# A change to a kernel

A Trainium2 kernel in Tile. Each change is traced through the code before it is run; then its result is given, and at the end why.

## The inputs

From the reference program:

~~~python
D_MODEL = 2048
BATCH = 1
SEQ = 256
DEPTH = 1
N_HEADS = 16
QK_NOPE_DIM = 128
ROPE_DIM = 64
V_HEAD_DIM = 128
Q_LORA_RANK = 512
KV_LORA_RANK = 512
MLA_WIDTH = N_HEADS * V_HEAD_DIM
CONV_WIDTH = D_MODEL
CONV_K = 3
ROPE_THETA = 10000.0
RMS_EPS = 1e-6
BLOCK_Q = 128
IN_SPLIT = [
    Q_LORA_RANK,
    KV_LORA_RANK,
    ROPE_DIM,
    MLA_WIDTH,
    CONV_WIDTH,
    CONV_WIDTH,
    CONV_WIDTH,
    CONV_WIDTH,
    D_MODEL,
    D_MODEL,
]
IN_TOTAL = sum(IN_SPLIT)
kernel_name = "hybrid_mla_shortconv_gated_merge"
_drawn_inputs = setup_inputs
def setup_inputs(seed: int = 0) -> dict:
    key = jax.random.key(seed)
    ks = jax.random.split(key, 16)
    f32 = jnp.float32
    def w(k, shape, fan_in):
        return jax.random.normal(k, shape, f32) * (fan_in ** -0.5)
    def gain(k, n):
        return 1.0 + 0.02 * jax.random.normal(k, (n,), f32)
    x = jax.random.normal(ks[0], (BATCH, SEQ, D_MODEL), f32)
    start = jax.random.randint(ks[1], (BATCH, 1), 0, 1024, dtype=jnp.int32)
    positions = start + jnp.arange(SEQ, dtype=jnp.int32)[None, :]
    return {
        "x": x,
        "positions": positions,
        "pre_norm_g": gain(ks[2], D_MODEL),
        "w_in": w(ks[3], (D_MODEL, IN_TOTAL), D_MODEL),
        "q_a_norm_g": gain(ks[4], Q_LORA_RANK),
        "w_q_b": w(ks[5], (Q_LORA_RANK, N_HEADS * (QK_NOPE_DIM + ROPE_DIM)), Q_LORA_RANK),
        "kv_a_norm_g": gain(ks[6], KV_LORA_RANK),
        "w_kv_b": w(ks[7], (KV_LORA_RANK, N_HEADS * (QK_NOPE_DIM + V_HEAD_DIM)), KV_LORA_RANK),
        "conv_w": w(ks[8], (CONV_K, CONV_WIDTH), CONV_K),
        "w_o_mla": w(ks[9], (MLA_WIDTH, D_MODEL), MLA_WIDTH),
        "w_o_conv": w(ks[10], (CONV_WIDTH, D_MODEL), CONV_WIDTH),
        "w_out": w(ks[11], (D_MODEL, D_MODEL), D_MODEL),
        "post_norm_g": gain(ks[12], D_MODEL),
    }
def setup_inputs(seed=0):
    import zlib
    import numpy as np
    out = dict(_drawn_inputs(seed))
    spreads = {}
    factors = {'q_a_norm_g': 8.0, 'kv_a_norm_g': 8.0, 'post_norm_g': 4.103}
    for name, (base, spread) in spreads.items():
        noise = np.random.default_rng([zlib.crc32(name.encode()), seed]).standard_normal(out[name].shape)
        drawn = base * np.exp(spread * noise) if base else spread * noise
        out[name] = __import__('jax').numpy.asarray(drawn.astype(out[name].dtype))
    for name, factor in factors.items():
        out[name] = (out[name] * factor).astype(out[name].dtype)
    return out
~~~

## The kernel

This version passes the check below.

~~~python
import math
from contextlib import ExitStack
import numpy as np
import concourse.bass as bass
import concourse.tile as tile
from concourse import mybir
from concourse._compat import with_exitstack
from concourse.masks import make_causal_mask, make_identity
F32 = mybir.dt.float32
F32R = mybir.dt.float32r
I32 = mybir.dt.int32
AF = mybir.ActivationFunctionType
ALU = mybir.AluOpType
PSUM = bass.MemoryType.PSUM
P = 128
S = 256
NT = S // P
D = 2048
KD = D // P
H = 16
DN = 128
DR = 64
DV = 128
R = 512
KR = R // P
HG = 2
NG = H // HG
HV = 4
NV = H // HV
EPS = 1e-6
SCALE = 1.0 / math.sqrt(DN + DR)
MASKED = -3e38
UNIT = 2048
LINE = 32
HALF = UNIT // 2
SQ = S // 4
XW = S + R
PV = {}
_at = 0
for _name, _n in (
    ("pre_g", KD), ("q_g", KR), ("kv_g", KR),
    ("freq", 1), ("sign", 1),
):
    PV[_name] = (_at, _n)
    _at += _n
PV_N = _at
def _two_pi():
    from fractions import Fraction
    return Fraction("6.28318530717958647692528676655900576839433879875021164195")
def _parts_exact(bits, n):
    from fractions import Fraction
    x = _two_pi()
    out = []
    for _ in range(n):
        e = math.frexp(float(x))[1]
        q = Fraction(2) ** (e - bits)
        c = (x / q).__floor__() * q
        out.append(float(c))
        x -= c
    return out
FINE = _parts_exact(9, 7)
COARSE = _parts_exact(16, 3)
_terms = [(2.0**29 * c, 0, c) for c in FINE] + [(2.0**14 * c, 1, c) for c in FINE]
TERMS = [(w, c) for m, w, c in sorted(_terms, reverse=True) if m > 2.0**-29]
@with_exitstack
def tile_layer(ctx: ExitStack, tc: tile.TileContext, xw, x, pos, pvec, post_g, wc, wz, wcv, wkr, wqk, wqr, wv, cwr, wsq, out):
    nc = tc.nc
    def matmul(*a, **kw):
        return tc.keep_in_program_order(nc.tensor.matmul(*a, **kw))
    def transpose(*a):
        return tc.keep_in_program_order(nc.tensor.transpose(*a))
    const = ctx.enter_context(tc.tile_pool(name="const", bufs=1))
    top = ctx.enter_context(tc.tile_pool(name="top", bufs=1, side="right"))
    ssq = top.tile([P, NT, LINE // 2], F32, name="ssq")
    part = top.tile([P, LINE], F32, name="part")[:, :NT]
    row_s = [top.tile([P, LINE], F32, name=f"fss{t}")[:, :1] for t in range(NT)]
    row_r = [top.tile([P, LINE], F32, name=f"frr{t}")[:, :1] for t in range(NT)]
    top.tile([P, 184], F32, name="top_pad")
    wpool = ctx.enter_context(tc.tile_pool(name="wpool", bufs=1))
    psum = ctx.enter_context(tc.tile_pool(name="psum", bufs=1, space=PSUM))
    dram = ctx.enter_context(tc.tile_pool(name="dram", bufs=1, space=bass.MemoryType.DRAM))
    plan = []
    def add(ap, width=UNIT):
        plan.append((ap, width))
        return len(plan) - 1
    u_qa = [add(xw[i], 2 * XW) for i in range(KD // 2)]
    u_ckv = [add(wc[k]) for k in range(4)]
    u_kr = add(wkr, HALF)
    u_gate, u_head, u_grp = [[0] * 4 for _ in range(NV)], [[0] * 4 for _ in range(H)], {}
    made = {h: [] for h in range(H)}
    for h in range(H):
        g, second = divmod(h, HG)
        if g + 1 < NG:
            made[h].append(("a" if second else "r", g + 1))
    first = [("a", 0), ("r", 0), ("v", 0)]
    order = []
    for h in range(H):
        if h % HV == 0:
            order += [("z", 4 * (h // HV) + i) for i in range(3)]
            order += [("v", h // HV)] if h else []
            order += [("z", 4 * (h // HV) + 3)]
        order += (first if h == 0 else []) + [(h, 0), (h, 1), (h, 2)] + made[h] + [(h, 3)]
    for i, j in order:
        if i == "z":
            u_gate[j // 4][j % 4] = add(wz[j // 4, j % 4])
        elif i in ("a", "r", "v"):
            u_grp[i, j] = add({"a": wqk, "r": wqr, "v": wv}[i][j], R if i == "r" else UNIT)
        else:
            u_head[i][j] = add(wcv[i, j])
    u_d = [[[add(wsq[n, c, k]) for k in range(4)] for n in range(4)] for c in range(4)]
    out_order = [(c, k) for c in range(2) for k in range(3)] + [(0, 3), (1, 3)]
    out_order += [(c, k) for c in (2, 3) for k in range(4)]
    u_out = {ck: add(wsq[4, ck[0], ck[1]]) for ck in out_order}
    raws, splits, early = {}, {}, {}
    done = {"raw": 0, "split": 0}
    def load_raw(i):
        ap, w = plan[i]
        t = early.get(i)
        if t is None:
            t = wpool.tile([P, UNIT], F32, name=f"raw{i}", tag="raw", bufs=3)
        cuts = {0: (S, XW, 2 * XW), 1: (0, XW, 2 * XW), 2: (0, XW, 2 * XW)}.get(i, (0, w))
        for a, b in zip(cuts[:-1], cuts[1:]):
            nc.sync.dma_start(out=t[:, a:b], in_=ap[:, a:b])
        raws[i] = t
        if i == u_ckv[1]:
            tc.keep_in_program_order(nc.sync.dma_start(out=x_tok, in_=x))
    def split_unit(i):
        t, w = raws.pop(i), plan[i][1]
        parts = []
        if i == u_kr:
            t = t[:, :w].rearrange("p (k c) -> p k c", k=KD)
            for h in range(2):
                both = wpool.tile([P, HALF], F32R, name=f"whi{i}_{h}", tag="whi", bufs=5)
                both = both[:, :].rearrange("p (k j c) -> p k j c", k=KD // 2, j=2)
                ks = slice(h * KD // 2, (h + 1) * KD // 2)
                split_act(both[:, :, 0], both[:, :, 1], t[:, ks])
                parts.append(both.rearrange("p k j c -> p k (j c)"))
            splits[i] = parts
            return
        if i <= u_qa[-1]:
            hi, lo = (wpool.tile([P, HALF], F32R, name=f"{o}{i}", tag=o, bufs=5) for o in ("whi", "wlo"))
            for j in range(2):
                k, o = 2 * i + j, j * XW
                src = x_first if k == 0 else t[:, o : o + S]
                split_scaled(x_both, src, k)
                split_act(hi[:, j * R : (j + 1) * R], lo[:, j * R : (j + 1) * R], t[:, o + S : o + XW], True)
            splits[i] = [(hi, lo)]
            return
        for h in range(0, w, HALF):
            n = min(HALF, w - h)
            if u_out[3, 0] <= i < u_out[3, 3]:
                hi, lo = (op.tile([P, HALF], F32R, name=f"w{o}{i}_{h}") for o in ("hi", "lo"))
            else:
                hi = wpool.tile([P, HALF], F32R, name=f"whi{i}_{h}", tag="whi", bufs=5)
                lo = wpool.tile([P, HALF], F32R, name=f"wlo{i}_{h}", tag="wlo", bufs=5)
            split_act(hi[:, :n], lo[:, :n], t[:, h : h + n])
            parts.append((hi, lo))
        splits[i] = parts
    def ahead(i, raw=3, split=1):
        while done["raw"] < min(i + raw, len(plan)):
            load_raw(done["raw"])
            done["raw"] += 1
        while done["split"] < min(i + 1 + split, len(plan)):
            while done["raw"] <= done["split"]:
                load_raw(done["raw"])
                done["raw"] += 1
            split_unit(done["split"])
            done["split"] += 1
    def take(i):
        ahead(i)
        parts = splits.pop(i)
        def piece(j, n):
            o = j * n
            h, o = o // HALF, o % HALF
            return parts[h][0][:, o : o + n], parts[h][1][:, o : o + n]
        return piece
    def bank(name, tag="mm", bufs=4):
        return psum.tile([P, 512], F32, name=name, tag=tag, bufs=bufs)
    def product(ps, a, b, first, last):
        (ah, al), (bh, bl) = a, b
        matmul(ps, ah, bh, start=first, stop=False)
        matmul(ps, ah, bl, start=False, stop=False)
        matmul(ps, al, bh, start=False, stop=last)
    def halves(blocks):
        for ps, w, both, first, _ in blocks:
            matmul(ps[:, :], w[0], both, start=first, stop=False)
        for ps, w, both, _, last in blocks:
            matmul(ps[:, :S], w[1], both[:, :S], start=False, stop=last)
    def split_act(hi, lo, src, keep=False):
        a = nc.scalar.activation(hi, src, AF.Copy)
        b = nc.vector.tensor_tensor(lo, src, hi.bitcast(F32), op=ALU.subtract)
        if keep:
            tc.keep_in_program_order(a)
            tc.keep_in_program_order(b)
    pv = const.tile([P, -(-PV_N // LINE) * LINE + S], F32, name="pv")
    nc.scalar.dma_start(out=pv[:, :], in_=pvec)
    x_first = pv[:, -(-PV_N // LINE) * LINE :]
    def col(name, k=0):
        o, _ = PV[name]
        return pv[:, o + k : o + k + 1]
    ident = const.tile([P, P], F32, name="ident")
    make_identity(nc, ident[:, :])
    ones = const.tile([P, P], F32, name="ones")
    nc.gpsimd.memset(ones[:, :], 1.0)
    mhalf = const.tile([P, 1], F32, name="mhalf")
    nc.gpsimd.memset(mhalf[:, :], -0.5)
    hpi = const.tile([P, 1], F32, name="hpi")
    nc.gpsimd.memset(hpi[:, :], math.pi / 2)
    warm = const.tile([P, 1], F32, name="warm")
    nc.scalar.activation(warm[:, :], mhalf[:, :], AF.Sigmoid)
    idle = bank("idle", tag="st", bufs=1)
    for _ in range(9):
        matmul(idle[:, :P], ones[:, :], ones[:, :], start=True, stop=True)
    const.tile([P, LINE - 8 + 112], F32, name="const_pad")
    cos_t = const.tile([P, S], F32, name="cos_t")
    sin_t = const.tile([P, S], F32, name="sin_t")
    r_x = const.tile([P, S], F32, name="r_x")
    r_both = const.tile([P, LINE], F32, name="r_both")
    r_col, r_sq = r_both[:, :NT], r_both[:, NT : 2 * NT]
    main = ctx.enter_context(ExitStack())
    hp = main.enter_context(tc.tile_pool(name="hp", bufs=1))
    x_both = hp.tile([P, KD, 2 * S], F32R, name="x_both")
    fstack = main.enter_context(ExitStack())
    fp = fstack.enter_context(tc.tile_pool(name="fp", bufs=1, side="right"))
    at_f = fp.tile([P, H, S], F32, name="at_f")
    cv_f = fp.tile([P, KD, S], F32, name="cv_f")
    bstack = main.enter_context(ExitStack())
    bp = bstack.enter_context(tc.tile_pool(name="bp", bufs=1, side="right"))
    qa = bp.tile([P, KR, 2 * S], F32R, name="qa")
    ckv = bp.tile([P, KR, 2 * S], F32R, name="ckv")
    kr = bp.tile([P, 2, S], F32R, name="kr")
    mask = bp.tile([P, 3 * P], F32, name="mask")
    nc.gpsimd.memset(mask[:, :], 0.0)
    for o in (0, 2 * P):
        make_causal_mask(nc, mask[:, o : o + P], mask_val=MASKED)
    lat_f = {n: at_f[:, 4 * i : 4 * i + 4, :].rearrange("p (t k) s -> p t (k s)", t=NT) for i, n in enumerate(("qa", "ckv"))}
    kr_f, kr_g = at_f[:, 8, :], at_f[:, 9, :]
    x_tok = cv_f[:, :, :].rearrange("p (t k) s -> p t (k s)", t=NT)
    n = 2 * XW // S
    for i, area in enumerate((cv_f[:, :n, :], cv_f[:, n : 2 * n, :], at_f[:, H - n :, :])):
        early[u_qa[3 + i]] = area.rearrange("p k s -> p (k s)")
    def temp(name, shape=(P, S), dt=F32, bufs=2, tag=None):
        tag, n = tag or name.rstrip("0123456789_"), shape[-1]
        if n % LINE == 0:
            return bp.tile(list(shape), dt, name=name, tag=tag, bufs=bufs)
        return bp.tile([P, -(-n // LINE) * LINE], dt, name=name, tag=tag, bufs=bufs)[:, :n]
    def turned(src, via, n):
        via = via[:, : P * n]
        v = via.rearrange("p (q k x) -> p q k x", q=4, k=n)
        nc.vector.transpose(v.rearrange("p q k x -> p k q x"), src)
        far = dram.tile([P, P * n], F32, name="far", tag=f"far{n}", bufs=4)
        def go():
            f = far[:, :].rearrange("(q y) (i m) -> i y q m", q=4, i=4)
            for i in range(4):
                m = via[32 * i : 32 * i + 32, :].rearrange("y (q m) -> y q m", q=4)
                tc.keep_in_program_order(nc.gpsimd.dma_start(out=f[i], in_=m))
        def come(dst):
            tc.keep_in_program_order(nc.gpsimd.dma_start(out=dst, in_=far[:, :]))
        return go, come
    def by_rows(t, n):
        return t.rearrange("p (i k x) -> p k i x", i=4, k=n)
    def quarters(t):
        return t.rearrange("p k (i x) -> p k i x", i=4)
    def split_scaled(dst, src, k):
        if k == 0:
            a = nc.vector.tensor_scalar(dst[:, k, :S], src, col("pre_g", k), None, op0=ALU.mult)
        else:
            a = nc.scalar.activation(dst[:, k, :S], src, AF.Copy, scale=col("pre_g", k))
        tc.keep_in_program_order(a)
        tc.keep_in_program_order(
            nc.vector.scalar_tensor_tensor(
                dst[:, k, S:], src, col("pre_g", k), dst[:, k, :S].bitcast(F32), op0=ALU.mult, op1=ALU.subtract
            )
        )
    def squares(name, chunks):
        ss = temp(f"ss_{name}", (P, NT), tag="rms_s")
        for t, (src, junk) in enumerate(chunks):
            a = nc.scalar.activation(junk, src, AF.Square, accum_out=ss[:, t : t + 1])
            if name == "x":
                tc.keep_in_program_order(a)
        return ss
    def inverse_root(r, v):
        tc.keep_in_program_order(
            nc.gpsimd.tensor_tensor(r, v, mhalf[:, :].to_broadcast([P, NT]), op=ALU.pow)
        )
    def input_norm():
        ss = squares("x", [(x_tok[:, t, :], x_tok[:, t, :]) for t in range(NT)])
        v = temp("v_x", (P, NT), tag="rms_v")
        nc.vector.tensor_scalar(v[:, :], ss[:, :], 1.0 / D, EPS, op0=ALU.mult, op1=ALU.add)
        inverse_root(r_col[:, :], v[:, :])
        nc.vector.tensor_tensor(r_sq[:, :], r_col[:, :], r_col[:, :], op=ALU.mult)
        dgs = []
        for t in range(NT):
            dg = temp(f"dg{t}", (P, P), tag=f"rms_d{t}", bufs=1)
            nc.vector.tensor_scalar(dg[:, :], ident[:, :], r_col[:, t : t + 1], None, op0=ALU.mult)
            dgs.append(dg)
        return dgs
    def input_rows(dgs):
        rb = bank("rb", tag="st", bufs=1)
        for t in range(NT):
            matmul(rb[:, t * P : (t + 1) * P], ones[:, :], dgs[t][:, :], start=True, stop=True)
        nc.scalar.activation(r_x[:, :], rb[:, :S], AF.Copy)
    def whole(dst, ps):
        t = temp("half")
        nc.scalar.activation(t[:, :], ps[:, S:], AF.Copy)
        nc.vector.tensor_tensor(dst, ps[:, :S], t[:, :], op=ALU.add)
    def rows(dst):
        nc.vector.tensor_tensor(dst, dst, r_x[:, :], op=ALU.mult)
    def tables():
        pi = temp("ta_i", (P, SQ), I32, 1)
        for q in range(4):
            nc.gpsimd.dma_start(
                out=pi[32 * q : 32 * q + 32, :], in_=pos[:, SQ * q : SQ * (q + 1)].to_broadcast([32, SQ])
            )
        y, n1, n2, r = (temp(f"ta_{n}", (P, SQ), bufs=1) for n in "ymnr")
        def scale(*a, **kw):
            tc.keep_in_program_order(nc.gpsimd.tensor_scalar(*a, **kw))
        def minus(*a):
            tc.keep_in_program_order(nc.gpsimd.tensor_tensor(*a, op=ALU.subtract))
        tc.keep_in_program_order(nc.gpsimd.tensor_copy(y[:, :], pi[:, :]))
        scale(r[:, :], y[:, :], col("freq"), None, op0=ALU.mult)
        def less(r, n, c):
            scale(y[:, :], n[:, :], c, None, op0=ALU.mult)
            minus(r[:, :], r[:, :], y[:, :])
        inv = 1.0 / (2.0 * math.pi)
        big, small = 1.5 * 2.0**38, 1.5 * 2.0**23
        scale(y[:, :], r[:, :], inv, None, op0=ALU.mult)
        scale(n1[:, :], y[:, :], big, big, op0=ALU.add, op1=ALU.subtract)
        minus(n2[:, :], y[:, :], n1[:, :])
        scale(n2[:, :], n2[:, :], small, small, op0=ALU.add, op1=ALU.subtract)
        for w, c in TERMS:
            less(r, (n1, n2)[w], c)
        scale(n1[:, :], r[:, :], inv, small, op0=ALU.mult, op1=ALU.add)
        scale(n1[:, :], n1[:, :], small, None, op0=ALU.subtract)
        for c in COARSE:
            less(r, n1, c)
        yield
        lim = float(np.nextafter(np.float32(math.pi), np.float32(0)))
        tc.keep_in_program_order(nc.vector.tensor_scalar(r[:, :], r[:, :], lim, -lim, op0=ALU.min, op1=ALU.max))
        nc.vector.scalar_tensor_tensor(y[:, :], r[:, :], -1.0, r[:, :], op0=ALU.mult, op1=ALU.max)
        tc.keep_in_program_order(nc.scalar.activation(n2[:, :], r[:, :], AF.Sin))
        tc.keep_in_program_order(nc.scalar.activation(n1[:, :], y[:, :], AF.Sin, bias=hpi[:, :], scale=-1.0))
        yield
        for o in range(4):
            for q in range(4):
                to, ti = slice(32 * o, 32 * o + 32), slice(32 * q, 32 * q + 32)
                for dst, src in ((cos_t, n1), (sin_t, n2)):
                    tc.keep_in_program_order(nc.gpsimd.tensor_copy(dst[to, SQ * q : SQ * (q + 1)], src[ti, :]))
        yield
        tc.keep_in_program_order(
            nc.vector.tensor_scalar(sin_t[:, :], sin_t[:, :], col("sign"), None, op0=ALU.mult)
        )
        yield
    def rope(src, dst):
        a, b = temp("rp_a", bufs=1), temp("rp_b", bufs=1)
        nc.vector.tensor_tensor(a[:, :], src, cos_t[:, :], op=ALU.mult)
        for q in range(4):
            i, o = slice(32 * q, 32 * q + 32), slice(32 * (q ^ 1), 32 * (q ^ 1) + 32)
            nc.vector.tensor_tensor(b[o, :], src[i, :], sin_t[i, :], op=ALU.mult)
        nc.vector.tensor_tensor(dst, a[:, :], b[:, :], op=ALU.add)
    def latent_products(pss, k, w, wk):
        cols = [x_both[:, k, o : o + P] for o in (0, P, S, S + P)]
        wh, wl_ = w(wk, R)
        for i, ws, first, last in ((0, wh, True, False), (2, wh, False, False), (0, wl_, False, True)):
            for t in range(NT):
                matmul(
                    pss[t][:, :], cols[i + t], ws, start=first and k == 0, stop=last and k == KD - 1
                )
    def latent_norm(name, pss):
        f = lat_f[name]
        ss = squares(name, [(pss[t][:, :], f[:, t, :]) for t in range(NT)])
        v, r = temp(f"v_{name}", (P, NT), tag="rms_v"), temp(f"r_{name}", (P, NT), tag="rms_r")
        nc.vector.scalar_tensor_tensor(v[:, :], ss[:, :], 1.0 / R, r_sq[:, :], op0=ALU.mult, op1=ALU.mult)
        nc.vector.tensor_scalar(v[:, :], v[:, :], EPS, None, op0=ALU.add)
        inverse_root(r[:, :], v[:, :])
        nc.vector.tensor_tensor(r[:, :], r[:, :], r_col[:, :], op=ALU.mult)
        for t in range(NT):
            nc.scalar.activation(f[:, t, :], pss[t][:, :], AF.Copy, scale=r[:, t : t + 1])
    def latent_turn(name, both, g, tags):
        f = lat_f[name]
        for j2 in range(2):
            ps = bank(f"lt_{name}{j2}", tag=tags[j2][0], bufs=tags[j2][1])
            for j in range(2):
                for t in range(NT):
                    o, b = j * S + t * P, 2 * j2 + j
                    transpose(ps[:, o : o + P], f[:, t, b * P : (b + 1) * P], ident[:, :])
            for j in range(2):
                b, src = 2 * j2 + j, ps[:, j * S : (j + 1) * S]
                nc.scalar.activation(both[:, b, :S], src, AF.Copy, scale=col(g, b))
                nc.vector.scalar_tensor_tensor(
                    both[:, b, S:], src, col(g, b), both[:, b, :S].bitcast(F32), op0=ALU.mult, op1=ALU.subtract
                )
    table_parts = tables()
    next(table_parts)
    ps_q = [bank(f"qa{t}") for t in range(NT)]
    for i in range(KD // 2):
        ahead(u_qa[i], raw=3 + len(early), split=0)
        w = take(u_qa[i])
        for j in range(2):
            latent_products(ps_q, 2 * i + j, w, j)
    ps_c = [bank(f"ckv{t}") for t in range(NT)]
    for i in range(4):
        w = take(u_ckv[i])
        for k4 in range(4):
            latent_products(ps_c, 4 * i + k4, w, k4)
        if i == 0:
            next(table_parts)
        if i == 1:
            dg = input_norm()
            latent_norm("qa", ps_q)
            next(table_parts)
    ahead(u_kr)
    w = splits.pop(u_kr)
    ps = bank("kr")
    for k in range(KD):
        matmul(ps[:, :], w[k // 8][:, k % 8], x_both[:, k, :], start=k == 0, stop=k == KD - 1)
    input_rows(dg)
    latent_norm("ckv", ps_c)
    whole(kr_f, ps)
    nc.vector.tensor_copy(kr_g[:DR, :], kr_f[DR:, :])
    nc.vector.tensor_copy(kr_g[DR:, :], kr_f[:DR, :])
    nc.vector.tensor_tensor(kr_f, kr_f, kr_g, op=ALU.add)
    def key_rope():
        rows(kr_f)
        rope(kr_f, kr_f)
        split_act(kr[:, 0, :], kr[:, 1, :], kr_f)
    def pair(name, shape, bufs=1):
        return [temp(f"{name}_{n}", shape, F32R, bufs, tag=f"{name}_{n}") for n in ("hi", "lo")]
    groups = {}
    def narrow(names, w, j, src, **kw):
        pss = [bank(n, **kw) for n in names]
        halves([
            (ps, w((j + i) * KR + k, P), src[:, k, :], k == 0, k == KR - 1)
            for i, ps in enumerate(pss) for k in range(KR)
        ])
        for ps in pss:
            f = temp("f")
            whole(f[:, :], ps)
            yield f
    def group_a(g):
        qn, kn = pair("qn", (P, HG, S)), temp("kn", (P, 2, HG, S), F32R, 1)
        w = take(u_grp["a", g])
        for n, src, hi, lo in (("qn", qa, qn[0], qn[1]), ("kn", ckv, kn[:, 0], kn[:, 1])):
            for j, f in enumerate(narrow([f"{n}{g}_{j}" for j in range(HG)], w, HG * (n == "kn"), src)):
                split_act(hi[:, j, :], lo[:, j, :], f[:, :])
        groups["a", g] = qn, kn
    def group_r(g):
        qr = temp("qr", (P, HG, S), F32R)
        kw = {} if g else {"tag": "cv", "bufs": 2}
        (f,) = narrow([f"qr{g}"], take(u_grp["r", g]), 0, qa, **kw)
        rope(f[:, :], f[:, :])
        for j in range(HG):
            own, other = (slice(DR * i, DR * i + DR) for i in (j, 1 - j))
            split_act(qr[own, j, :], qr[other, j, :], f[own, :])
        groups["r", g] = qr
    def group_v(v):
        vv = pair("vv", (P, NT, HV * DV))
        w = take(u_grp["v", v])
        for t in range(NT):
            ps = bank(f"vv{v}_{t}")
            for k in range(KR):
                c = [ckv[:, k, o + t * P : o + (t + 1) * P] for o in (0, S)]
                product(ps[:, :], c, w(k, HV * DV), k == 0, k == KR - 1)
            split_act(vv[0][:, t, :], vv[1][:, t, :], ps[:, :])
        groups["v", v] = vv
    def make(i, j):
        {"a": group_a, "r": group_r, "v": group_v}[i](j)
    def scores(h):
        (qn, kn), qr = groups["a", h // HG], groups["r", h // HG]
        j = h % HG
        sc = bank(f"sc{h}", tag="st", bufs=1)
        t0, t1 = slice(0, P), slice(P, S)
        mm = matmul
        o = sc[:, :S].rearrange("p (i k) -> p i k", i=2)
        mm(o, qn[0][:, j, t0], kn[:, :, j, :P], start=True, stop=False)
        mm(sc[:, :P], qn[1][:, j, t0], kn[:, 0, j, :P], start=False, stop=False)
        mm(o, qr[:, j, t0], kr[:, :, :P], start=False, stop=True)
        o = sc[:, S:]
        product(o, [a[:, j, t1] for a in qn], [kn[:, i, j, :] for i in range(2)], True, False)
        for i in range(2):
            mm(o, qr[:, j, t1], kr[:, i, :], start=False, stop=i == 1)
        if h == 0:
            temp("pad", (P, 4 * LINE), bufs=1)
        p = temp("p", (P, 3 * P), bufs=2)
        half = temp("sc_half", (P, P), bufs=1)
        nc.scalar.activation(half[:, :], sc[:, P:S], AF.Copy)
        nc.vector.tensor_tensor(p[:, :P], sc[:, :P], half[:, :], op=ALU.add)
        nc.vector.tensor_tensor(p[:, :P], p[:, :P], mask[:, :P], op=ALU.add)
        nc.vector.tensor_tensor(p[:, P:], sc[:, S:], mask[:, P:], op=ALU.add)
        mx, sm, rs = temp("mx", (P, NT)), temp("sm", (P, NT)), temp("rs", (P, NT))
        nb = temp("nb", (P, NT))
        for t in range(NT):
            o = slice(t * P, (2 * t + 1) * P)
            nc.vector.reduce_max(mx[:, t : t + 1], p[:, o], axis=mybir.AxisListType.X)
        nc.vector.tensor_scalar(nb[:, :], mx[:, :], -SCALE, None, op0=ALU.mult)
        for t in range(NT):
            o = slice(t * P, (2 * t + 1) * P)
            nc.scalar.activation(
                p[:, o], p[:, o], AF.Exp, bias=nb[:, t : t + 1], scale=SCALE,
                accum_out=sm[:, t : t + 1],
            )
        nc.vector.reciprocal(rs[:, :], sm[:, :])
        for t in range(NT):
            o = slice(t * P, (2 * t + 1) * P)
            nc.vector.tensor_scalar(p[:, o], p[:, o], rs[:, t : t + 1], None, op0=ALU.mult)
        go, come = turned(p[:, :], temp("via", (P, 3 * P), bufs=1), 3)
        go()
        return p, lambda: come(p[:, :])
    def turn(p):
        pt = temp("pt", (P, 2, 3 * P), F32R, 1)
        hi, lo = (pt[:, j : j + 1, :].rearrange("p o (k q) -> p (o k) q", k=3) for j in range(2))
        split_act(quarters(hi), quarters(lo), by_rows(p[:, :], 3), True)
        return pt
    def values(h, pt):
        vv = groups["v", h // HV]
        j = h % HV
        o = bank(f"o{h}", tag="o", bufs=1)
        vs = slice(j * DV, (j + 1) * DV)
        both = o[:, :].rearrange("p (i q) -> p i q", i=2)
        mm = matmul
        mm(both, vv[0][:, 0, vs], pt[:, :, :S], start=True, stop=False)
        mm(o[:, :S], vv[1][:, 0, vs], pt[:, 0, :S], start=False, stop=False)
        mm(o[:, P:S], vv[1][:, 1, vs], pt[:, 0, S:], start=False, stop=False)
        mm(both[:, :, P:], vv[0][:, 1, vs], pt[:, :, S:], start=False, stop=True)
        at = at_t[:, h // HV, :, :].rearrange("p t (i k x) -> p t i k x", i=4, k=HV)[:, :, :, j, :]
        f = temp("f")
        whole(f[:, :], o)
        nc.vector.tensor_tensor(at, f[:, :].rearrange("p (t i x) -> p t i x", t=NT, i=4), at, op=ALU.mult)
    at_t = at_f[:, :, :].rearrange("p (v t k) s -> p v t (k s)", v=NV, t=NT)
    z_ps = {}
    def quarter(pss, w, i, between=None):
        for t in range(NT):
            if t and between:
                between()
            for k4 in range(4):
                k = 4 * i + k4
                a = [x_both[:, k, o + t * P : o + (t + 1) * P] for o in (0, S)]
                product(pss[t][:, :], a, w(k4, 512), k == 0, k == KD - 1)
    def gates(v, i, between=None):
        if i == 0:
            z_ps["now"] = [bank(f"z{v}_{t}") for t in range(NT)]
        quarter(z_ps["now"], take(u_gate[v][i]), i, between)
    def gates_done(v):
        for t in range(NT):
            ps, g, r = z_ps["now"][t], at_t[:, v, t, :], r_col[:, t : t + 1]
            nc.scalar.activation(g, ps[:, :], AF.Sigmoid, scale=r)
            nc.vector.scalar_tensor_tensor(g, ps[:, :], r, g, op0=ALU.mult, op1=ALU.mult)
    def gates_turn(v, t):
        g = at_t[:, v, t, :]
        go, come = turned(g, temp("cw", (P, 512), bufs=2), 4)
        go()
        return lambda: come(g)
    cv_t = cv_f[:, :, :].rearrange("p (j t k) s -> p j t (k s)", j=4, t=NT)
    cv_ps = {}
    def channels(h, i):
        if i == 0:
            cv_ps["now"] = [bank(f"cv{h}_{t}", tag="cv", bufs=2) for t in range(NT)]
        quarter(cv_ps["now"], take(u_head[h][i]), i)
        if i == 3:
            channels_done(*divmod(h, 4))
    def channels_done(j, n):
        for t in range(NT):
            ps, r = cv_ps["now"][t], r_col[:, t : t + 1]
            w, u = cv_w[:, t, :], cv_t[:, j, t, :]
            if n == 0:
                nc.scalar.activation(u, ps[:, :], AF.Copy, scale=r)
            elif n == 1:
                nc.vector.scalar_tensor_tensor(u, ps[:, :], r, u, op0=ALU.mult, op1=ALU.mult)
            elif n == 2:
                nc.scalar.activation(w, ps[:, :], AF.Copy, scale=r)
            else:
                g = temp("cg", (P, 512), bufs=1)
                nc.scalar.activation(g[:, :], ps[:, :], AF.Sigmoid, scale=r)
                nc.vector.scalar_tensor_tensor(g[:, :], ps[:, :], r, g[:, :], op0=ALU.mult, op1=ALU.mult)
                nc.vector.tensor_tensor(w, w, g[:, :], op=ALU.mult)
    def channels_join(j, t):
        u, w = cv_t[:, j, t, :], cv_w[:, t, :]
        nc.vector.tensor_tensor(u, u, w, op=ALU.mult)
        via = temp("cw", (P, 512), bufs=2) if t else temp("mv2", (P, 512), bufs=1, tag="mv2x")
        go, come = turned(u, via, 4)
        go()
        return lambda: come(u)
    def taps(j, t):
        u, parts = cv_t[:, j, t, :], []
        def bring(dst, src):
            tc.keep_in_program_order(nc.gpsimd.dma_start(out=dst, in_=src))
        for d in (1, 2):
            m = temp(f"mv{d}", (P, 512), bufs=1, tag=f"mv{d}x")
            if t:
                bring(m[:d, :], cv_t[P - d :, j, 0, :])
            else:
                tc.keep_in_program_order(nc.gpsimd.memset(m[:d, :], 0.0))
            bring(m[d:, :], u[: P - d, :])
            parts.append(m[:, :])
        def tap(d):
            cw = temp("cw", (P, 512), bufs=2)
            bring(cw[:, :], cwr[2 - d : 3 - d, 512 * j : 512 * (j + 1)].to_broadcast([P, 512]))
            return cw
        def join(dst, a, b, op):
            tc.keep_in_program_order(nc.vector.tensor_tensor(dst, a, b, op=op))
        cws = [tap(d) for d in (1, 2)]
        yield
        for a, cw in zip(parts, cws):
            join(a, a, cw[:, :], ALU.mult)
        join(parts[0], parts[0], parts[1], ALU.add)
        cw = tap(0)
        yield
        join(u, u, cw[:, :], ALU.mult)
        join(u, u, parts[0], ALU.add)
        yield
    cv_w = bp.tile([P, NT, 512], F32, name="cv_w")
    tap, coming, ps_by_head = None, [], {}
    def arrive():
        coming.pop(0)()
    def score(h):
        ps_by_head[h], come = scores(h)
        coming.append(come)
    for h in range(H):
        v, at = divmod(h, HV)
        if at == 0:
            for i in range(4):
                if v == 0 and i == 1:
                    def turn_keys():
                        latent_turn("ckv", ckv, "kv_g", (("mm", 4), ("mm", 4)))
                        next(table_parts)
                    gates(v, i, turn_keys)
                else:
                    gates(v, i)
                if v == 0 and i == 0:
                    latent_turn("qa", qa, "q_g", (("st", 1), ("o", 1)))
                elif v == 0 and i == 2:
                    key_rope()
                elif v and i == 0:
                    arrive()
                elif v and i == 1:
                    pt = turn(ps_by_head.pop(h - 1))
                    next(tap)
                elif v and i == 2:
                    values(h - 1, pt)
                    make("v", v)
            if v:
                next(tap)
            gates_done(v)
        if h == 0:
            for i in first:
                make(*i)
            channels(h, 0)
        if h < H - 1:
            score(h)
        if h:
            channels(h, 0)
        if at == 0:
            coming.append(gates_turn(v, 0))
        channels(h, 1)
        if at == 0:
            arrive()
            coming.append(gates_turn(v, 1))
        else:
            pt = turn(ps_by_head.pop(h - 1))
        if h == H - 2:
            score(h + 1)
        if at == 2 or h == H - 1:
            next(tap)
        if at and h < H - 1:
            arrive()
        channels(h, 2)
        if at:
            values(h - 1, pt)
        else:
            arrive()
            if v:
                coming.append(channels_join(v - 1, 0))
        for i in made[h]:
            make(*i)
        if h == H - 1:
            pt = turn(ps_by_head.pop(h))
        channels(h, 3)
        if at == 2 or h == H - 1:
            next(tap)
        while coming and h < H - 1:
            arrive()
        if h == H - 1:
            values(h, pt)
        if at == 3:
            coming.append(channels_join(v, 1))
        if at == 1:
            tap = taps(v, 1)
            next(tap)
        elif at == 3 and h + 1 < H or h == H - 2:
            tap = taps(v, 0)
            next(tap)
    coming.append(channels_join(3, 0))
    while coming:
        arrive()
    bstack.close()
    cp = main.enter_context(tc.tile_pool(name="cp", bufs=1))
    at_both = cp.tile([P, H, 2 * S], F32R, name="at_both")
    cv_both = cp.tile([P, KD, 2 * S], F32R, name="cv_both")
    dp = main.enter_context(tc.tile_pool(name="dp", bufs=1))
    def split_turned(src, both, c, t):
        ks, ts = slice(4 * c, 4 * c + 4), slice(t * P, (t + 1) * P)
        lo = slice(t * P + S, (t + 1) * P + S)
        split_act(quarters(both[:, ks, ts]), quarters(both[:, ks, lo]), by_rows(src, 4), True)
    def split_branch(i):
        for t in range(NT):
            split_turned(at_t[:, i, t, :], at_both, i, t)
    def split_channels(i):
        j, t = divmod(i, NT)
        split_turned(cv_t[:, j, t, :], cv_both, j, t)
    def tokens(c, n, cols):
        pss = [bank(f"sq{c}_{n}_{t}") for t in range(NT)]
        for kk in range(4):
            w = take(u_d[c][n][kk])
            if c == 0 and n == 0:
                split_branch(kk)
            if c == 0 and n in (1, 2):
                split_channels(4 * (n - 1) + kk)
            for t in range(NT):
                for k4 in range(4):
                    k = 4 * kk + k4
                    a = [cols[:, k, o + t * P : o + (t + 1) * P] for o in (0, S)]
                    product(pss[t][:, :], a, w(k4, 512), k == 0, k == KD - 1)
        return pss
    def wide(name, t, bufs=1):
        return dp.tile([P, 512], F32, name=f"{name}{t}", tag=f"{name}{t}", bufs=bufs)
    def features(c, m, m_both):
        for t in range(NT):
            split_turned(m[t][:, :], m_both, c, t)
    waiting = m_both = None
    for c in range(4):
        gates = []
        for n in range(2):
            pss = tokens(c, n, x_both)
            if waiting is not None:
                features(c - 1, waiting, m_both)
                waiting = None
            sg = []
            for t in range(NT):
                g = wide(f"sg{n}_", t)
                nc.scalar.activation(g[:, :], pss[t][:, :], AF.Sigmoid, scale=r_col[:, t : t + 1])
                sg.append(g)
            gates.append(sg)
        m = gates[0]
        pss = tokens(c, 2, at_both)
        if c == 0:
            fstack.close()
            merged_pool = ctx.enter_context(tc.tile_pool(name="merged_pool", bufs=1, side="right"))
            m_both = merged_pool.tile([P, KD, 2 * S], F32R, name="m_both")
        for t in range(NT):
            nc.vector.tensor_tensor(m[t][:, :], pss[t][:, :], m[t][:, :], op=ALU.mult)
        pss = tokens(c, 3, cv_both)
        steps = []
        for t in range(NT):
            y = gates[1][t]
            nc.vector.tensor_tensor(y[:, :], pss[t][:, :], y[:, :], op=ALU.mult)
            nc.vector.tensor_tensor(m[t][:, :], m[t][:, :], y[:, :], op=ALU.add)
            steps.append(turned(m[t][:, :], y[:, :], 4))
        for go, _ in steps:
            go()
        for t, (_, come) in enumerate(steps):
            come(m[t][:, :])
        waiting = m
    def out_product(ps, t, w, kk):
        ts = slice(t * P, (t + 1) * P)
        for k4 in range(4):
            k = 4 * kk + k4
            product(ps[:, :], (m_both[:, k, ts], m_both[:, k, t * P + S : (t + 1) * P + S]), w(k4, 512), k == 0, k == KD - 1)
    def out_products(pss, w, kk):
        for t in range(NT):
            out_product(pss[t], t, w, kk)
    pss = [[bank(f"out{c}_{t}") for t in range(NT)] for c in range(2)]
    for i, (c, kk) in enumerate(out_order[:3]):
        w = take(u_out[c, kk])
        if i == 2:
            features(3, waiting, m_both)
        out_products(pss[c], w, kk)
    main.close()
    op = ctx.enter_context(tc.tile_pool(name="op", bufs=1))
    xr = op.tile([P, NT, D], F32, name="xr")
    og = op.tile([P, NT, D], F32, name="og")
    gb = op.tile([P, D], F32, name="gb")
    nc.scalar.dma_start(out=gb[:, :], in_=post_g.to_broadcast([P, D]))
    nc.scalar.dma_start(out=xr[:, :, :], in_=x)
    def out_block(c, t, ps):
        cs = slice(512 * c, 512 * c + 512)
        junk = op.tile([P, 512], F32, name=f"junk{c}_{t}", tag="junk", bufs=2)
        nc.scalar.activation(junk[:, :], ps[:, :], AF.Square, accum_out=ssq[:, t, c : c + 1])
        og_now = nc.vector.tensor_tensor(og[:, t, cs], ps[:, :], gb[:, cs], op=ALU.mult)
        if c == 3:
            tc.keep_in_program_order(og_now)
            return row_norm(t)
    last = []
    def row_norm(t):
        ss, rr = row_s[t], row_r[t]
        nc.scalar.activation(ss[:, :], ssq[:, t, 3:4], AF.Sqrt, scale=1.0 / D, bias=part[:, t : t + 1])
        tc.keep_in_program_order(nc.vector.reciprocal(rr[:, :], ss[:, :]))
        return rr
    def finish(t, rr):
        for a, b in ((0, 256), (256, 512), (512, 1024), (1024, 1536), (1536, 2048)):
            cs = slice(a, b)
            nc.vector.scalar_tensor_tensor(
                og[:, t, cs], og[:, t, cs], rr[:, 0:1], xr[:, t, cs], op0=ALU.mult, op1=ALU.add
            )
            nc.sync.dma_start(out=out[t * P : (t + 1) * P, cs], in_=og[:, t, cs])
    for c, kk in out_order[3:6]:
        out_products(pss[c], take(u_out[c, kk]), kk)
    for c in range(3):
        if c == 2:
            pss.append([bank(f"out{c}_{t}") for t in range(NT)])
        for kk in range(4) if c == 2 else (3,):
            out_products(pss[c], take(u_out[c, kk]), kk)
        for t in range(NT):
            out_block(c, t, pss[c][t])
    nc.vector.reduce_sum(part[:, :], ssq[:, :, :3], axis=mybir.AxisListType.X)
    nc.vector.tensor_scalar(part[:, :], part[:, :], 1.0 / D, EPS, op0=ALU.mult, op1=ALU.add)
    pss = [bank(f"out3_{t}") for t in range(NT)]
    for t in range(NT):
        for kk in range(4):
            if t == 0:
                last.append(take(u_out[3, kk]))
            out_product(pss[t], t, last[kk], kk)
        finish(t, out_block(3, t, pss[t]))
def _cols(w):
    k, n = w.shape
    return np.ascontiguousarray(
        w.reshape(k // P, P, n // P, P).transpose(2, 1, 0, 3)
    ).reshape(n // P, P, k)
def _feat(v):
    return v.reshape(-1, P).T
def kernel(x, positions, pre_norm_g, w_in, q_a_norm_g, w_q_b, kv_a_norm_g, w_kv_b,
           conv_w, w_o_mla, w_o_conv, w_out, post_norm_g):
    import concourse.bacc as bacc
    from concourse.bass_utils import run_bass_kernel_spmd
    arr = lambda a: np.asarray(a)
    x, w_in, w_q_b, w_kv_b = arr(x), arr(w_in), arr(w_q_b), arr(w_kv_b)
    conv_w, w_o_mla, w_o_conv, w_out = arr(conv_w), arr(w_o_mla), arr(w_o_conv), arr(w_out)
    x2 = x.reshape(S, D)
    sizes = [R, R, DR, D, D, D, D, D, D, D]
    cuts = np.cumsum([0] + sizes)
    q_a, c_kv, k_r, z, c_in, b_g, c_g, z_c, g_m, g_c = (
        w_in[:, a:b] for a, b in zip(cuts[:-1], cuts[1:])
    )
    wq = w_q_b.reshape(R, H, DN + DR)
    wkv = w_kv_b.reshape(R, H, DN + DV)
    def grouped(w):
        w = _cols(np.ascontiguousarray(w).reshape(R, -1)).reshape(NG, -1, P, R)
        return np.ascontiguousarray(w.transpose(0, 2, 1, 3)).reshape(NG, P, -1)
    wv = np.ascontiguousarray(wkv[:, :, DN:]).reshape(KR, P, NV, HV * DV)
    wv = np.ascontiguousarray(wv.transpose(2, 1, 0, 3)).reshape(NV, P, -1)
    wqk = np.concatenate([grouped(wq[:, :, :DN]), grouped(wkv[:, :, :DN])], axis=2)
    freq = (10000.0 ** (-np.arange(0, DR, 2) / DR)).astype(np.float32)
    pv = np.zeros((P, PV_N), np.float32)
    cols = {
        "pre_g": _feat(arr(pre_norm_g)), "q_g": _feat(arr(q_a_norm_g)), "kv_g": _feat(arr(kv_a_norm_g)),
        "freq": np.tile(freq, 4)[:, None],
        "sign": np.repeat(np.array([1, -1, 1, -1], np.float32), 32)[:, None],
    }
    for name, (o, n) in PV.items():
        pv[:, o : o + n] = cols[name]
    xt = x2.T.reshape(KD, P, S)
    arrays = {
        "xw": np.concatenate([xt, q_a.reshape(KD, P, R)], axis=2).reshape(
            KD // 2, 2, P, XW
        ).transpose(0, 2, 1, 3).reshape(KD // 2, P, 2 * XW),
        "x": np.ascontiguousarray(x2.reshape(NT, P, D).transpose(1, 0, 2)),
        "pos": arr(positions).reshape(1, S),
        "pvec": np.concatenate([pv, np.zeros((P, -PV_N % LINE), np.float32), xt[0]], axis=1),
        "post_g": arr(post_norm_g).reshape(1, D),
        "wc": c_kv.reshape(4, 4, P, R).transpose(0, 2, 1, 3).reshape(4, P, UNIT),
        "wz": z.reshape(4, 4, P, 4, 512).transpose(3, 0, 2, 1, 4).reshape(4, 4, P, UNIT),
        "wcv": np.stack([
            w.reshape(4, 4, P, 4, 512).transpose(3, 0, 2, 1, 4).reshape(4, 4, P, UNIT)
            for w in (c_g, c_in, b_g, z_c)
        ], axis=1).reshape(H, 4, P, UNIT),
        "wkr": np.ascontiguousarray(k_r.reshape(KD, P, DR).transpose(1, 0, 2)).reshape(P, KD * DR),
        "wqk": np.ascontiguousarray(wqk),
        "wqr": grouped(wq[:, :, DN:]),
        "wv": wv,
        "cwr": np.ascontiguousarray(conv_w),
        "wsq": np.stack([
            w.reshape(4, 4, P, 4, 512).transpose(3, 0, 2, 1, 4).reshape(4, 4, P, UNIT)
            for w in (g_m, g_c, w_o_mla, w_o_conv, w_out)
        ]),
    }
    nc = bacc.Bacc("TRN2", target_bir_lowering=False, num_devices=1)
    ins, args = {}, []
    for name, a in arrays.items():
        ins[f"{name}_dram"] = a
        args.append(
            nc.dram_tensor(f"{name}_dram", a.shape, mybir.dt.from_np(a.dtype), kind="ExternalInput").ap()
        )
    args.append(nc.dram_tensor("out_dram", (S, D), F32, kind="ExternalOutput").ap())
    with tile.TileContext(nc, schedule_with_timeline_sim=True) as tc:
        tile_layer(tc, *args)
    r = run_bass_kernel_spmd(nc, [ins], core_ids=[0])
    return r.results[0]["out_dram"].reshape(1, S, D)
~~~

## The check

Each version is built for the chip and then run in the instruction-level simulator with its race detector on. The run must end, and the outputs must be finite and agree with the reference within bounds. A version can fail by a data race, a semaphore race, a deadlock, NaN or inf, wrong values, a read of memory that it has not written, or a refusal by the build. The simulator fills memory that was never written with NaN and refuses most reads of bytes that still belong to an earlier tile. Tile gives a tile its slot at its first write; tiles of one tag take their slots in the order in which the code first writes them, while other ready work may be reordered; a deadlock over slots is found when the kernel is built.

## Change 1, to the kernel above

~~~diff
--- before.py
+++ after.py
@@ -122,6 +122,8 @@
         for a, b in zip(cuts[:-1], cuts[1:]):
             nc.sync.dma_start(out=t[:, a:b], in_=ap[:, a:b])
         raws[i] = t
+        if i == u_qa[5]:
+            tc.keep_in_program_order(nc.sync.dma_start(out=tables_pi, in_=pos))
         if i == u_ckv[1]:
             tc.keep_in_program_order(nc.sync.dma_start(out=x_tok, in_=x))
     def split_unit(i):
@@ -306,12 +308,9 @@
         nc.vector.tensor_tensor(dst, ps[:, :S], t[:, :], op=ALU.add)
     def rows(dst):
         nc.vector.tensor_tensor(dst, dst, r_x[:, :], op=ALU.mult)
+    tables_pi = temp("ta_i", (P, SQ), I32, 1)
     def tables():
-        pi = temp("ta_i", (P, SQ), I32, 1)
-        for q in range(4):
-            nc.gpsimd.dma_start(
-                out=pi[32 * q : 32 * q + 32, :], in_=pos[:, SQ * q : SQ * (q + 1)].to_broadcast([32, SQ])
-            )
+        pi = tables_pi
         y, n1, n2, r = (temp(f"ta_{n}", (P, SQ), bufs=1) for n in "ymnr")
         def scale(*a, **kw):
             tc.keep_in_program_order(nc.gpsimd.tensor_scalar(*a, **kw))
@@ -863,7 +862,7 @@
             KD // 2, 2, P, XW
         ).transpose(0, 2, 1, 3).reshape(KD // 2, P, 2 * XW),
         "x": np.ascontiguousarray(x2.reshape(NT, P, D).transpose(1, 0, 2)),
-        "pos": arr(positions).reshape(1, S),
+        "pos": np.repeat(arr(positions).reshape(4, SQ), 32, axis=0),
         "pvec": np.concatenate([pv, np.zeros((P, -PV_N % LINE), np.float32), xt[0]], axis=1),
         "post_g": arr(post_norm_g).reshape(1, D),
         "wc": c_kv.reshape(4, 4, P, R).transpose(0, 2, 1, 3).reshape(4, P, UNIT),
~~~

### Trace

1. Hunks in order.
   - `load_raw` gains `nc.sync.dma_start(out=tables_pi, in_=pos)` for `i == u_qa[5]`, kept in program order on the sync queue.
   - `tables_pi = temp("ta_i", (P, SQ), I32, 1)` moves out of `tables()` into the body of `tile_layer`. Tag `ta_i` and one slot stay as they were.
   - Four gpsimd DMAs, the only writes of `pi`, go, and `pi = tables_pi` takes their place.
   - The host array `pos` changes from (1, 256) to (128, 64).

2. Host layout. `reshape(4, SQ)` gives four rows of 64 positions, and `repeat(..., 32, axis=0)` puts row q on partitions 32q to 32q+31. The removed DMAs placed `pos[:, 64q : 64q+64]` on the same partitions. The values are equal, so this hunk is consistent. No other line reads `pos`.

3. Operands of the new DMA. Destination [128, 64] int32, source [128, 64] int32, 256 bytes per partition and 32 KiB in all. There is no cast, so the Trainium skill's rule that casting DMAs belong to GpSimd does not bite. `temp` returns the tile itself here because 64 % 32 == 0, so `out=` gets a tile without `[:, :]`. Whether the builder takes it in that form is not shown by the printed lines.

4. Name scope. `load_raw` is defined earlier than `tables_pi`, but the name is looked up at call time. The first call of `load_raw` comes through `ahead`, from the loop over `u_qa`, after the assignment. The closure closes there.

5. Space. The tile has the same shape, tag and pool as before. Slots go by first write, so only the moment of allocation could move. No growth.

6. Who writes `pi` before its first read? `tables()` is a generator, and the driver says `table_parts = tables()` followed by `next(table_parts)`. That `next` runs the body as far as the first `yield`. Inside that stretch stands `nc.gpsimd.tensor_copy(y[:, :], pi[:, :])`, followed by the frequency scale, all terms of `TERMS` and the `COARSE` reduction.

7. When is the DMA emitted? After `next(table_parts)` come the `ps_q` banks and then the loop. At i = 0, `ahead(u_qa[0], raw=3 + len(early), split=0)` has `len(early)` = 3, hence raw = 6, and `done["raw"]` runs from 0 to 6. `load_raw(5)` is called here, and `u_qa[5]` = 5, so the DMA is emitted in this first trip. Middle trip i = 3: `done["raw"]` goes on to 8 and then 9, and the condition does not match. Last trip i = 7: no match either. The write therefore appears once, behind the first `next`.

8. Could an earlier call of `ahead` or `load_raw` have emitted it? Between the building of `plan` and `next(table_parts)` there are only definitions, constants, `idle` matmuls, the mask and `early` filling. None calls `ahead`, `take` or `load_raw`. The question stays open toward failure.

9. Could scheduling put the DMA before the copy? Dependencies are tracked from the order in which instructions are traced. The copy is traced first as a reader with no writer; the DMA comes second as a writer, so it is ordered behind the read as write-after-read. No read-after-write edge makes the copy wait for the DMA. Program-order pins act within gpsimd and within sync, and they do not reverse this.

10. What the copy meets: `tables_pi` has no writer at that point, and no slot by the rule that a slot comes at the first write. The four removed DMAs were its only producers, and their waits went with them. The read is of memory never written, certain on every schedule. Everything derived from it (`r`, `n1`, `n2`, `sin_t`, `cos_t`) would also be spoiled, but that lies downstream.

11. Remaining neighbours. The new DMA sits on the sync queue between raw 5 and raw 6 and waits for the tile's reader. The ready work on gpsimd ahead of that reader is memsets, the masks and the `pvec` wait for `col("freq")`. No cycle forms from these lines: the copy does not depend on the DMA.

12. Weighing. The certain fault is the position copy traced ahead of its only writer. NaN or wrong rotations would come after it, and a refusal by the build over the missing slot would be the same fault under another label. Forecast: the check should fail on a read of never-written memory in `tensor_copy(y, pi)`.

Verdict before the run: it reads memory that it has not written, or goes out of bounds (chance of passing: 3 in 100).

### Result

The version read memory that it had not written, or went out of bounds.

~~~text
RuntimeError: Attempt to read data for sbuf tensor ta_i_131 (id: 29) accessed memory that's uninitialized
~~~

## Trying a fix

Step 10 found this fault, with the order given in step 7: `ta_i_131` is the tile of tag `ta_i`, held as `tables_pi`. The repair must trace its sync DMA before the first `next(table_parts)`, so that the copy waits for the load.

~~~diff
--- before.py
+++ after.py
@@ -390,4 +390,5 @@
                     both[:, b, S:], src, col(g, b), both[:, b, :S].bitcast(F32), op0=ALU.mult, op1=ALU.subtract
                 )
+    ahead(u_qa[0], raw=3 + len(early), split=-1)
     table_parts = tables()
     next(table_parts)
~~~

Units 0 to 5 and then `pos` are now traced before the copy, which gains a read-after-write wait. With `split=-1` the split bound is 0, so no split moves; the loop's first `ahead` finds six loads done. No tile is added, and the three `raw` slots take units 0 to 2 as before. The remaining risk is a semaphore or data race that the early stop hid; it looks small. Chance of passing: 88 in 100.

The patched version passed the check.

The run confirms the order and shows neither a hidden semaphore race nor a data race; the patched version was not run on a chip. The patch cures the fault: the copy now has a traced producer to wait for. The position load stays on the sync queue behind unit 5, so no part of the change is given up. Only the tracing of the first six loads and of the position load moves ahead of the table work.

## Why change 1 failed

The deciding rule comes from how Tile traces dependencies: a read waits only for writers traced before it. Before the change, the four gpsimd DMAs stood in `tables()` just ahead of `tensor_copy(y[:, :], pi[:, :])`, so they were traced first whenever the generator was started. A chip would be harmed too: the copy would take whatever those SBUF bytes held as positions, and the sine and cosine tables would come from it (not run).

The trace in hindsight. The forecast was right, and steps 6, 7, 9 and 10 decided it; they hold, but for one count in step 7: trip i = 3 starts with `done["raw"]` already at 8 and only takes it to 9, on which nothing rests. Step 11 has one false detail: it puts the `pvec` wait for `col("freq")` ahead of the reader, but `scale(r[:, :], y[:, :], col("freq"), ...)` comes after `tensor_copy(y[:, :], pi[:, :])`, so that wait is behind the copy. The forecast does not rest on it.

Step 3 left open whether `out=` takes the tile without `[:, :]`; the patched version keeps that line and passes, so the form is accepted. Step 12 left open a refusal by the build over the missing slot; the message reports an attempted read of the tensor instead.

To carry over. When a load moves out of a generator or helper into a lazily called loader, find the trip in which the loader emits it, and check that this comes before the first `next` or call that traces a read of that tile.
